# Hybrid convolution, pooling and gated feed-forward block with split-precision matrix products

A Trainium2 kernel in raw Bass, and a series of changes to it. Each change is traced through the code, then its result is given.

Each engine runs one hand-ordered instruction stream, and semaphores are the only order between streams. TensorE makes every product in three passes over high and low float32r parts and writes four PSUM slots of two banks; its jobs ahead of the feed-forward block are numbered in `J`, and `pe_done` counts them. The long convolution is shared: VectorE accumulates some taps, while ScalarE writes tap products into the ring `prod` and Pool adds them into `conv`, counted by `product_done` and `light_step`, until `conv_join` merges both sums. Pool also forms the window sums that VectorE turns into differences, counted by `window_step` and `d_step`. ScalarE makes most high parts and VectorE most of the matching low parts, and `act_hi_done` and `act_lo_done` count the activation parts in the order of `PIECES`.

## The inputs

The reference program's inputs, by name, type and shape:

~~~text
x: float32 [1, 1024, 1024]
norm_mix_g: float32 [1, 1024]
w_in: float32 [1, 1024, 1536]
conv_a_w: float32 [1, 31, 512]
conv_a_b: float32 [1, 512]
ln_a_g: float32 [1, 512]
ln_a_b: float32 [1, 512]
pool_w: float32 [1, 4, 128, 128]
pool_scale: float32 [1, 512]
w_out: float32 [1, 1024, 1024]
norm_ffn_g: float32 [1, 1024]
w_up: float32 [1, 1024, 5632]
conv_f_w: float32 [1, 3, 2816]
conv_f_b: float32 [1, 2816]
w_down: float32 [1, 2816, 1024]
norm_final_g: float32 [1024]
~~~

## The kernel

This version passes the check below. Parts that the changes do not touch are left out, as marked.

~~~python
from contextlib import ExitStack
import concourse.bass as bass
from concourse import mybir
P = 128
BANK = 512
F32 = mybir.dt.float32
F32R = mybir.dt.float32r
ALU = mybir.AluOpType
ACT = mybir.ActivationFunctionType
def hybrid_block(nc, x, norm_mix_g, w_in, conv_a_w, conv_a_b, ln_a_g, ln_a_b, pool_w, pool_scale,
                 w_out, norm_ffn_g, w_up, conv_f_w, conv_f_b, w_down, norm_final_g, out):
    _, SEQ, D = x.shape
    DEPTH, TAPS, D_CONV = conv_a_w.shape
    GROUPS, GDIM = pool_w.shape[1:3]
    D_FF = w_down.shape[1]
    FTAPS = conv_f_w.shape[1]
    WINDOWS = (2, 4, 8, 16)
    EPS = 1e-6
    KT = D // P
    TT = SEQ // P
    HALF = SEQ // 2
    HT = TT // 2
    CT = D_CONV // P
    FT = D_FF // P
    CHUNKS = FT // 2
    W2 = 2 * P
    assert DEPTH == 1 and SEQ == D == 2 * BANK and GDIM == P and GROUPS == CT == 4
    assert FT == 2 * CHUNKS and CHUNKS % 2 == 1 and FTAPS == 3 and KT == TT == 8
    x_rows = x.rearrange("b (m p) d -> p (b m) d", p=P)
# ... lines 30 to 32 left out
    w_up_v = w_up[0].rearrange("(k p) n -> p k n", p=P)
    w_down_v = w_down[0].rearrange("(k p) n -> p k n", p=P)
    pool_w_v = pool_w[0].rearrange("g c d -> c g d")
    counter = [0]
    def jobs(n):
        counter[0] += n
        return list(range(counter[0] - n, counter[0]))
    CONV_SLOT = 3
    SLOT, J = {}, {}
    for key, s in (
            [(("t1", 0), 3), (("t1", 1), 0), (("t1", 2), 1), (("t1", 3), 2), (("t1", 4), 3),
             (("t1", 5), 1), (("t1", 6), 3), (("t1", 7), 1), (("const",), 3)] +
            [(("in", n), (n + 2) % 3) for n in range(2 * CT + 2)] + [(("in", 2 * CT + 2), 0)] +
            [(("ln", 0, 0), 1), (("ln", 0, 1), 2), (("back", 0, 0), 1), (("back", 0, 1), 2), (("in", 2 * CT + 3), 0)] +
            [(("pool", n), 0) for n in range(GROUPS)] +
            [(("out", 0), 1), (("out", 1), 2), (("out", 2), 0), (("t2", 0), 1), (("t2", 1), 1),
             (("ln", 1, 0), 3), (("ln", 1, 1), 0), (("out", 3), 2), (("back", 1, 0), 3), (("back", 1, 1), 0),
             (("out", 4), 1), (("t2", 2), 3), (("t2", 3), 0), (("out", 5), 2), (("t2", 4), 1),
             (("out", 6), 3), (("t2", 5), 2), (("out", 7), 0), (("t2", 6), 3), (("t2", 7), 0)]):
        J[key] = jobs(1)[0]
        SLOT[J[key]] = s
    J_CONST = J["const",]
    J_T1, J_OUT, J_T2 = ([J[kind, m] for m in range(TT)] for kind in ("t1", "out", "t2"))
    J_IN = [J["in", n] for n in range(2 * CT + GROUPS)]
    J_POOL = [J["pool", n] for n in range(GROUPS)]
    J_LN, J_BACK = ([[J[kind, h, b] for b in range(2)] for h in range(2)] for kind in ("ln", "back"))
    F_SLOT = 1
    UPS = 4
    J_FFN = jobs(UPS)[0]
    J_BODY = counter[0]
    BODY = UPS + TT
    SLOT |= {J_FFN + n: (F_SLOT + n) % 4 for n in range(UPS)}
    def up_job(i, r):
        return J_FFN + r if isinstance(i, int) and i == 0 else i * BODY + (J_BODY - BODY + r)
    def down_job(i, m):
        if isinstance(i, int) and i == CHUNKS - 1:
            return J_BODY + i * BODY + m
        return i * BODY + (J_BODY + UPS + m)
    IN_COLS = (0, D_CONV, W2, D_CONV + W2, 2 * D_CONV + W2, 2 * D_CONV)
    OUT_ROWS = (0, 2, 6, 4)
    U_OUT = len(IN_COLS)
    U_FFN = U_OUT + len(OUT_ROWS)
    W_SLOT = (0, 1, 2, 0, 1, 2, 0, 1, 2, 3)
    def ffn_slot(kind, i):
        return 0 if isinstance(i, int) and i == CHUNKS - 1 and kind == "d" else "gvd".index(kind)
    POOL_UNITS = 3
    def half_count(q, t):
        return 2 * t + q + 1 if q < 2 else 2 * q + t + 1
    HI0, LO0 = 2 * U_FFN, 2 * (U_FFN - POOL_UNITS)
    def ffn_half(kind, i, t):
        if kind == "d":
            return 6 * (CHUNKS - 1) + 5 + t if isinstance(i, int) and i == CHUNKS - 1 else i * 6 + (9 + t)
        o = 2 * t + (kind == "v")
        return 1 + o if isinstance(i, int) and i == 0 else i * 6 + (o - 1)
    def raw_loads(q, par):
        return q * 8 + (16 - 8 * par)
    with ExitStack() as ctx:
        def sb(name, shape, dt=F32):
            return ctx.enter_context(nc.sbuf_tensor(name, shape, dt))
        def sem(name):
            return ctx.enter_context(nc.semaphore(name))
        ROWS = TAPS + 4
        BIAS, LN_G, LN_B, SCALE = range(TAPS, ROWS)
        x_sb = sb("x_sb", [P, TT, D])
        act_hi = sb("act_hi", [P, KT, SEQ], F32R)
        act_lo = sb("act_lo", [P, KT, SEQ], F32R)
        raw = sb("raw", [P, 2, 2 * D])
        w_hi = [sb(f"w_hi{s}", [P, 2 * D], F32R) for s in range(3)]
        w_lo = [sb(f"w_lo{s}", [P, 2 * D], F32R) for s in range(3)]
        tmp = sb("tmp", [P, 2, SEQ])
        RING = 8
        prod = sb("prod", [P, RING, HALF])
        ident = sb("ident", [P, P])
        chan = sb("chan", [P, CT, ROWS])
        fchan = sb("fchan", [P, FT, FTAPS + 1])
        inv_count = sb("inv_count", [P, WINDOWS[-1]])
        edge = sb("edge", [P, WINDOWS[-1]])
        eps = sb("eps", [P, 1])
        warm = sb("warm", [P, 1])
        IN, FFN, FINAL, LN = range(4)
        sumsq = sb("sumsq", [P, 3, TT])
        std = sb("std", [P, 4, TT])
        rstd = sb("rstd", [P, 4, TT])
        bn = sb("bn", [P, TT, 6])
        mean_var = sb("mean_var", [P, TT, 2])
        shift = sb("shift", [P, TT])
        with nc.sbuf_tensor("pw_hi", [P, GROUPS, P], F32R) as pw_hi:
            with nc.sbuf_tensor("pw_lo", [P, GROUPS, P], F32R) as pw_lo:
                pass
        gain = sb("gain", [P, D])
        with nc.sbuf_tensor("conv", [P, 2, CT, HALF], F32) as conv:
            with nc.sbuf_tensor("tokens", [P, GROUPS, SEQ], F32) as tokens:
                pass
            with nc.sbuf_tensor("w_hi3", [P, 2 * D], F32R) as w_hi3:
                with nc.sbuf_tensor("w_lo3", [P, 2 * D], F32R) as w_lo3:
                    pass
        gv_hi = sb("gv_hi", [P, 2, 2, SEQ], F32R)
        gv_lo = sb("gv_lo", [P, 2, 2, SEQ], F32R)
        w_hi.append(w_hi3)
        w_lo.append(w_lo3)
        raw_rows = conv[:, 0, 0, :]
        raw_frows = tokens[:, :, :].rearrange("p a b -> p (a b)")[:, 0:D_FF]
        pw_raw = conv[:, 1, 0, :].rearrange("p (g d) -> p g d", g=GROUPS)
        u = x_sb[:, HT:TT, :]
        slot = [ctx.enter_context(nc.psum_tensor(f"slot{s}", [P, 2 * BANK], F32)) for s in range(4)]
        def slot_of(n):
            return slot[SLOT[n]]
# ... lines 140 to 188 left out
        PIECES = ([("t1", m) for m in range(TT)] + [("ya", 0, j) for j in range(CT)] +
# ... lines 190 to 192 left out
        DONE = {piece: n + 1 for n, piece in enumerate(PIECES)}
        LIGHT = {(0, 0): 1, (0, 1): 20, (1, 0): 11, (2, 0): 11, (1, 1): 10, (3, 0): 11, (2, 1): 14, (3, 1): 12}
# ... lines 195 to 200 left out
        WINDOW_STEPS = [sum(2 * (k + 1) for k in range(g, GROUPS)) for g in range(GROUPS)]
        LN_STEPS = 2 * HT + 2
# ... lines 203 to 216 left out
        def half_of(buf, columns, t):
            if columns:
                return buf.rearrange("p (k n) -> p k n", k=KT)[:, :, t * P:(t + 1) * P]
            return buf[:, t * D:(t + 1) * D]
        def whole(buf, columns):
            return buf.rearrange("p (k n) -> p k n", k=KT if columns else 2)
# ... lines 223 to 225 left out
            def load_x(m):
                sp.dma_start(x_sb[:, m, :], x_rows[:, m, :]).then_inc(x_loaded[m], 16)
            def load_gain(src):
                sp.dma_start(gain[:, :], src.broadcast_to([P, D])).then_inc(gain_loaded, 16)
# ... lines 230 to 239 left out
            def load_ffn(kind, i, par):
                if kind == "d":
                    src = w_down_v[:, bass.ds(i * 2, 2), :]
                else:
                    src = w_up_v[:, :, bass.ds(i * W2 + (D_FF if kind == "v" else 0), W2)]
                sp.dma_start(whole(raw[:, par, :], kind != "d"), src).then_inc(raw_loaded[par], 16)
# ... lines 246 to 275 left out
            def body(i, par, last=False):
                sp.wait_ge(lo_done, ffn_half("g", i, 1) + LO0)
                load_ffn("d", i - 1, par)
                if not last:
                    sp.wait_ge(lo_done, ffn_half("v", i, 1) + LO0)
                    load_ffn("g", i + 1, 1 - par)
                    sp.wait_ge(lo_done, ffn_half("d", i - 1, 1) + LO0)
                    load_ffn("v", i + 1, par)
# ... lines 284 to 299 left out
        def _(pool):
            nc.gpsimd.memset(ident[:, :], 0.0).then_inc(ident_ready, 1)
            pool.wait_ge(ident_ready, 1)
            nc.gpsimd.affine_select(out=ident[:, :], in_=ident[:, :], compare_op=ALU.not_equal, fill=1.0,
                                    base=0, pattern=[[-1, P]], channel_multiplier=1).then_inc(ident_ready, 1)
            nc.gpsimd.memset(eps[:, :], EPS).then_inc(small_ready, 1)
            for t in range(WINDOWS[-1]):
                nc.gpsimd.memset(inv_count[:, t:t + 1], 1.0 / (t + 1)).then_inc(small_ready, 1)
            def half_lo(q, t):
                s = W_SLOT[q]
                pool.wait_ge(hi_done, half_count(q, t))
                nc.gpsimd.tensor_tensor(half_of(w_lo[s][:, :], True, t), half_of(raw[:, q % 2, :], True, t),
                                        half_of(w_hi[s][:, :].bitcast(F32), True, t),
                                        ALU.subtract).then_inc(lo_pool_done, 1)
            def windows(g, before):
# ... lines 315 to 320 left out
                for b in range(g + 1):
                    w, dst = 2 ** b, tmp[:, b % 2, :]
                    if b:
                        pool.wait_ge(window_step, before + 2 * b)
                    nc.gpsimd.tensor_tensor(dst[:, w:SEQ], src[:, w:SEQ], src[:, 0:SEQ - w],
                                            ALU.add).then_inc(window_step, 1)
                    nc.gpsimd.tensor_copy(dst[:, 0:w], src[:, 0:w]).then_inc(window_step, 1)
                    src = dst
            def light_taps(j, h, first=1, end=TAPS):
                pool.wait_ge(first_tap_done, light_first[j, h] + 1)
                for s in range(first, min(end, LIGHT[j, h])):
                    n = light_before[j, h] + s - 1
                    pool.wait_ge(product_done, n + 1)
                    if s > 1:
                        pool.wait_ge(light_step, n)
                    dst = conv[:, h, j, (s if h == 0 else 0):HALF]
                    nc.gpsimd.tensor_tensor(dst, dst, prod[:, n % RING, (s if h == 0 else 0):HALF],
                                            ALU.add).then_inc(light_step, 1)
            for t in range(2):
# ... lines 340 to 348 left out
            light_taps(2, 0)
            light_taps(1, 1)
            light_taps(3, 0)
            windows(3, 0)
            windows(2, WINDOW_STEPS[3])
            light_taps(2, 1, 1, 8)
            windows(1, WINDOW_STEPS[2])
            light_taps(2, 1, 8)
            windows(0, WINDOW_STEPS[1])
            light_taps(3, 1)
        @block.scalar
        def _(act):
            def norm_std(row, m):
                n = row * TT + m + 1
                act.wait_ge(squares_done, n - 1)
                squares = (prod[:, 2 * (m % 2):2 * (m % 2) + 2, :].rearrange("p a n -> p (a n)") if row == IN
                           else tmp[:, m % 2, :])
                nc.scalar.activation(squares, x_sb[:, m, :], ACT.Square,
                                     accum_out=sumsq[:, row, m:m + 1]).then_inc(squares_done, 1)
                act.wait_ge(squares_done, n)
                nc.scalar.activation(std[:, row, m:m + 1], sumsq[:, row, m:m + 1], ACT.Sqrt,
                                     bias=eps[:, 0:1], scale=1.0 / D).then_inc(std_done, 1)
            def transposed_hi(n, m):
                act.wait_ge(pe_done, n + 1)
                nc.scalar.activation(act_hi[:, :, m * P:(m + 1) * P],
                                     slot_of(n)[:, :].rearrange("p (k n) -> p k n", k=KT),
                                     ACT.Copy).then_inc(act_hi_done, 1)
            def half_hi(q, t):
                s, columns = W_SLOT[q], q < U_OUT
                nc.scalar.activation(half_of(w_hi[s][:, :], columns, t),
                                     half_of(raw[:, q % 2, :], columns, t), ACT.Copy).then_inc(hi_done, 1)
            def unit_hi(q, last_user=None):
                act.wait_ge(raw_loaded[q % 2], raw_loads(q, q % 2))
                if last_user is not None:
                    act.wait_ge(pe_done, last_user + 1)
                for t in range(2):
                    half_hi(q, t)
            act.wait_ge(small_ready, 1)
            nc.scalar.activation(warm[:, :], eps[:, :], ACT.Sqrt)
            for m in range(TT):
                act.wait_ge(x_loaded[m], 16)
                norm_std(IN, m)
                if m >= 1:
                    transposed_hi(J_T1[m - 1], m - 1)
# ... lines 393 to 398 left out
            nc.scalar.activation(chan[:, :, :], consts[:, 0:CT * ROWS]
                                 .rearrange("p (c r) -> p c r", c=CT), ACT.Copy).then_inc(chan_ready, 1)
            nc.scalar.activation(fchan[:, :, :], consts[:, BANK:BANK + FT * (FTAPS + 1)]
                                 .rearrange("p (c r) -> p c r", c=FT), ACT.Copy).then_inc(chan_ready, 1)
            act.wait_ge(gate_half_done, 1)
            act.wait_ge(pe_done, J_T1[6] + 1)
            nc.scalar.activation(tmp[:, 0, 0:HALF], slot_of(J_IN[1])[:, 0:HALF], ACT.Sigmoid)\
              .then_inc(sig_half_done, 1)
            act.wait_ge(pool_w_loaded, 16)
            act.wait_ge(normed, TT)
            nc.scalar.activation(pw_hi[:, :, :], pw_raw, ACT.Copy).then_inc(pw_done, 1)
            def gate_sigmoid(j):
                n = J_IN[2 * j + 1]
                act.wait_ge(pe_done, n + 1)
                if j >= 2:
                    act.wait_ge(u_done, j - 1)
                a = HALF if j == 0 else 0
                nc.scalar.activation(tmp[:, j % 2, a:SEQ], slot_of(n)[:, a:SEQ], ACT.Sigmoid).then_inc(sig_done, 1)
            def pool_tokens(g):
                n = J_IN[2 * CT + GROUPS - 1 - g]
                act.wait_ge(pe_done, n + 1)
                nc.scalar.activation(tokens[:, g, :], slot_of(n)[:, :], ACT.Copy).then_inc(tokens_ready, 1)
            def light_products(j, h, first=0, end=TAPS):
                if first == 0:
                    if (j, h) == (0, 0):
                        act.wait_ge(u_half_done, 1)
                    else:
                        act.wait_ge(u_done, j + 1)
                    nc.scalar.activation(conv[:, h, j, :], u[:, j, h * HALF:(h + 1) * HALF], ACT.Identity,
                                         scale=chan[:, j, TAPS - 1:TAPS], bias=chan[:, j, BIAS:BIAS + 1])\
                      .then_inc(first_tap_done, 1)
                for s in range(max(first, 1), min(end, LIGHT[j, h])):
                    n = light_before[j, h] + s - 1
                    if n >= RING:
                        act.wait_ge(light_step, n - RING + 1)
                    a = max(h * HALF, s)
                    nc.scalar.activation(prod[:, n % RING, a - h * HALF:HALF], u[:, j, a - s:(h + 1) * HALF - s],
                                         ACT.Copy, scale=chan[:, j, TAPS - 1 - s:TAPS - s]).then_inc(product_done, 1)
            def ln_z(h):
                a = h * HT
                act.wait_ge(ln_step, LN_STEPS * h + 2 * HT)
                nc.scalar.activation(std[:, LN, a:a + HT], mean_var[:, a:a + HT, 1], ACT.Sqrt,
                                     bias=eps[:, 0:1]).then_inc(ln_std_done, 1)
                act.wait_ge(ln_step, LN_STEPS * (h + 1))
                for i in range(HT):
                    bank = slice((i % 2) * BANK, (i % 2 + 1) * BANK)
                    nc.scalar.activation(conv[:, h, i, :], slot_of(J_LN[h][i // 2])[:, bank], ACT.Identity,
                                         bias=shift[:, a + i:a + i + 1],
                                         scale=rstd[:, LN, a + i:a + i + 1]).then_inc(z_done, 1)
            def ln_silu(h):
                for j in range(CT):
                    n = J_BACK[h][j // 2]
                    y = slot_of(n)[:, (j % 2) * BANK:(j % 2 + 1) * BANK]
                    act.wait_ge(pe_done, n + 1)
                    nc.scalar.activation(y, y, ACT.Silu, scale=chan[:, j, LN_G:LN_G + 1],
                                         bias=chan[:, j, LN_B:LN_B + 1]).then_inc(silu_done, 1)
                    act.wait_ge(silu_done, h * CT + j + 1)
                    nc.scalar.activation(act_hi[:, j, h * HALF:(h + 1) * HALF], y,
                                         ACT.Copy).then_inc(act_hi_done, 1)
            unit_hi(2)
            light_products(0, 0)
            gate_sigmoid(0)
            act.wait_ge(pw_done, 2)
            light_products(0, 1, 0, 8)
            unit_hi(3, J_IN[2])
            light_products(0, 1, 8)
            gate_sigmoid(1)
            unit_hi(4, J_IN[3])
            light_products(1, 0)
            gate_sigmoid(2)
            unit_hi(5, J_IN[6])
            light_products(2, 0)
            light_products(1, 1)
            gate_sigmoid(3)
            unit_hi(6, J_IN[7])
            light_products(3, 0)
            pool_tokens(3)
            pool_tokens(2)
            unit_hi(7, J_IN[9])
            light_products(2, 1, 0, 8)
            pool_tokens(1)
            ln_z(0)
            light_products(2, 1, 8, 10)
            ln_silu(0)
            pool_tokens(0)
            def difference_hi(n):
                g = GROUPS - 1 - n
                act.wait_ge(d_step, 3 * (n + 1))
                nc.scalar.activation(act_hi[:, CT + g, :], tokens[:, g, :], ACT.Copy).then_inc(act_hi_done, 1)
            def pool_output(n):
                g = GROUPS - 1 - n
                act.wait_ge(pe_done, J_POOL[n] + 1)
                nc.scalar.activation(act_hi[:, CT + g, :], slot_of(J_POOL[n])[:, :], ACT.Copy,
                                     scale=chan[:, g, SCALE:SCALE + 1]).then_inc(act_hi_done, 1)
            difference_hi(0)
            difference_hi(1)
            difference_hi(2)
            pool_output(0)
            pool_output(1)
            light_products(2, 1, 10)
            difference_hi(3)
            unit_hi(8, J_IN[2 * CT + 3])
            pool_output(2)
            act.wait_ge(act_lo_done, DONE["diff", GROUPS - 1])
            unit_hi(9)
            pool_output(3)
            light_products(3, 1)
            def ffn_hi(kind, i, t, q, par, last_user=None):
                act.wait_ge(raw_loaded[par], raw_loads(q, par))
                if last_user is not None:
                    act.wait_ge(pe_done, last_user + 1)
                nc.scalar.activation(half_of(w_hi[ffn_slot(kind, i)][:, :], kind != "d", t),
                                     half_of(raw[:, par, :], kind != "d", t), ACT.Copy).then_inc(hi_done, 1)
            def t2_std(m):
                act.wait_ge(x1_done, m + 1)
                if m >= 2:
                    act.wait_ge(pe_done, J_T2[m - 2] + 1)
                norm_std(FFN, m)
            t2_std(0)
            t2_std(1)
            transposed_hi(J_T2[0], 0)
            t2_std(2)
            transposed_hi(J_T2[1], 1)
            ln_z(1)
            t2_std(3)
            ln_silu(1)
            transposed_hi(J_T2[2], 2)
            for m in range(HT, TT):
# ... lines 527 to 536 left out
            def body(i, par, first=False, last=False):
# ... lines 538 to 543 left out
                for t in range(2):
# ... lines 545 to 548 left out
                    if not first:
                        act.wait_ge(gv_lo_done, i * 2 + (t - 1))
                    nc.scalar.activation(tmp[:, t, :], slot[(F_SLOT + 2 * t) % 4][:, :], ACT.Identity,
                                         scale=c[:, FTAPS - 1:FTAPS], bias=c[:, FTAPS:FTAPS + 1])\
                      .then_inc(last_tap_done, 1)
                    if not last:
                        ffn_hi("g", i + 1, t, gq, gpar, gate)
                    act.wait_ge(gate_taps, i * 2 + (t + 1))
                    nc.scalar.activation(tmp[:, t, :], tmp[:, t, :], ACT.Silu).then_inc(gate_silu, 1)
                    if not last:
                        ffn_hi("v", i + 1, t, vq, vpar, value)
                    act.wait_ge(gated, i * 2 + (t + 1))
                    nc.scalar.activation(gv_hi[:, par, t, :], tmp[:, t, :], ACT.Copy).then_inc(gv_hi_done, 1)
            body(0, 0, first=True)
            with act.Fori(1, CHUNKS - 2, 2) as i:
# ... lines 564 to 574 left out
        def _(dve):
            def norm_apply(row, m, gains):
                n = row * TT + m + 1
                dve.wait_ge(std_done, n)
                nc.vector.reciprocal(rstd[:, row, m:m + 1], std[:, row, m:m + 1]).then_inc(rstd_done, 1)
                dve.wait_ge(rstd_done, n)
                dve.wait_ge(gain_loaded, 16 * gains)
                if row == FINAL:
                    if m >= 4:
                        dve.wait_ge(stored[m % 4], 16)
                    dst, done = raw[:, m % 4 // 2, (m % 2) * D:(m % 2 + 1) * D], out_ready
                else:
                    dst, done = tmp[:, m % 2, :], normed
                nc.vector.scalar_tensor_tensor(dst, x_sb[:, m, :], rstd[:, row, m:m + 1], gain[:, :],
                                               ALU.mult, ALU.mult).then_inc(done, 1)
            def transposed_lo(n, m, count):
                dve.wait_ge(act_hi_done, count)
                cols = slice(m * P, (m + 1) * P)
                nc.vector.tensor_tensor(act_lo[:, :, cols], slot_of(n)[:, :].rearrange("p (k n) -> p k n", k=KT),
                                        act_hi[:, :, cols].bitcast(F32), ALU.subtract).then_inc(act_lo_done, 1)
            def unit_lo(q):
                s, columns = W_SLOT[q], q < U_OUT
                for t in range(2):
                    dve.wait_ge(hi_done, 2 * q + t + 1)
                    nc.vector.tensor_tensor(half_of(w_lo[s][:, :], columns, t),
                                            half_of(raw[:, q % 2, :], columns, t),
                                            half_of(w_hi[s][:, :].bitcast(F32), columns, t),
                                            ALU.subtract).then_inc(lo_done, 1)
# ... lines 603 to 610 left out
            def one_tap(j, h):
# ... lines 612 to 627 left out
                last_step[j, h] = conv_count[0]
            def conv_join(j, h):
                a = LIGHT[j, h] if h == 0 else 0
                dve.wait_ge(first_tap_done, light_first[j, h] + 1)
                if LIGHT[j, h] > 1:
                    dve.wait_ge(light_step, light_before[j, h] + LIGHT[j, h] - 1)
                dve.wait_ge(conv_step, last_step[j, h])
                nc.vector.tensor_tensor(conv[:, h, j, a:HALF], conv_sum[j, h][:, a:HALF], conv[:, h, j, a:HALF],
                                        ALU.add).then_inc(conv_done[h], 1)
            def conv_taps(*runs):
                for n in range(max(r[2] for r in runs)):
                    for j, h, count in runs:
                        if n < count:
                            one_tap(j, h)
            def make_u(j, half=None):
                dve.wait_ge(sig_half_done if half == 0 else sig_done, j + 1)
                a, e = (0, SEQ) if half is None else (half * HALF, (half + 1) * HALF)
                nc.vector.tensor_tensor(u[:, j, a:e], slot_of(J_IN[2 * j])[:, a:e], tmp[:, j % 2, a:e],
                                        ALU.mult).then_inc(u_half_done if half == 0 else u_done, 1)
            def pool_difference(g):
                n = GROUPS - 1 - g
                w, sums = WINDOWS[g], tmp[:, g % 2, :]
                dve.wait_ge(window_step, WINDOW_STEPS[g])
                dve.wait_ge(small_ready, 1 + WINDOWS[-1])
                if n:
                    dve.wait_ge(d_step, 3 * n)
                nc.vector.tensor_tensor(edge[:, 0:w - 1], sums[:, 0:w - 1], inv_count[:, 0:w - 1],
                                        ALU.mult).then_inc(d_step, 1)
                nc.vector.scalar_tensor_tensor(tokens[:, g, w - 1:SEQ], sums[:, w - 1:SEQ], 1.0 / w,
                                               tokens[:, g, w - 1:SEQ], ALU.mult, ALU.subtract)\
                  .then_inc(d_step, 1)
                dve.wait_ge(d_step, 3 * n + 1)
                nc.vector.tensor_tensor(tokens[:, g, 0:w - 1], edge[:, 0:w - 1], tokens[:, g, 0:w - 1],
                                        ALU.subtract).then_inc(d_step, 1)
            def ln_stats(h):
                a, base = h * HT, LN_STEPS * h
                for i in range(HT):
                    n = J_LN[h][i // 2]
                    dve.wait_ge(pe_done, n + 1)
                    nc.vector.bn_stats(bn[:, a + i, :], slot_of(n)[:, (i % 2) * BANK:(i % 2 + 1) * BANK])\
                      .then_inc(ln_step, 1)
                for i in range(HT):
                    dve.wait_ge(ln_step, base + i + 1)
                    nc.vector.bn_aggr(mean_var[:, a + i, :], bn[:, a + i, :]).then_inc(ln_step, 1)
                dve.wait_ge(ln_std_done, h + 1)
                nc.vector.reciprocal(rstd[:, LN, a:a + HT], std[:, LN, a:a + HT]).then_inc(ln_step, 1)
                dve.wait_ge(ln_step, base + 2 * HT + 1)
                nc.vector.scalar_tensor_tensor(shift[:, a:a + HT], mean_var[:, a:a + HT, 0], -1.0,
                                               rstd[:, LN, a:a + HT], ALU.mult, ALU.mult).then_inc(ln_step, 1)
            def ya_lo(h, first=0, end=CT):
                for j in range(first, end):
                    cols = slice(h * HALF, (h + 1) * HALF)
                    dve.wait_ge(act_hi_done, DONE["ya", h, j])
                    nc.vector.tensor_tensor(act_lo[:, j, cols],
                                            slot_of(J_BACK[h][j // 2])[:, (j % 2) * BANK:(j % 2 + 1) * BANK],
                                            act_hi[:, j, cols].bitcast(F32), ALU.subtract)\
                      .then_inc(act_lo_done, 1)
            def x1(m):
                dve.wait_ge(pe_done, J_OUT[m] + 1)
                if m >= HT:
                    dve.wait_ge(x_loaded[m], 32)
                nc.vector.tensor_tensor(x_sb[:, m, :], x_sb[:, m, :], slot_of(J_OUT[m])[:, :],
                                        ALU.add).then_inc(x1_done, 1)
            def t2_lo(m):
                transposed_lo(J_T2[m], m, DONE["t2", m])
            def difference_lo(n):
                g = GROUPS - 1 - n
                dve.wait_ge(act_hi_done, DONE["diff", n])
                nc.vector.tensor_tensor(act_lo[:, CT + g, :], tokens[:, g, :], act_hi[:, CT + g, :].bitcast(F32),
                                        ALU.subtract).then_inc(act_lo_done, 1)
            def yb_lo(n):
                g = GROUPS - 1 - n
                dve.wait_ge(act_hi_done, DONE["yb", n])
                nc.vector.scalar_tensor_tensor(act_lo[:, CT + g, :], slot_of(J_POOL[n])[:, :],
                                               chan[:, g, SCALE:SCALE + 1], act_hi[:, CT + g, :].bitcast(F32),
                                               ALU.mult, ALU.subtract).then_inc(act_lo_done, 1)
            dve.wait_ge(normed, TT)
            dve.wait_ge(chan_ready, 2)
            make_u(0, 0)
            dve.wait_ge(u_half_done, 1)
            conv_taps((0, 0, 14))
            make_u(0, 1)
            dve.wait_ge(u_done, 1)
            conv_taps((0, 0, 16), (0, 1, 11))
            conv_join(0, 0)
            unit_lo(3)
            make_u(1)
            dve.wait_ge(u_done, 2)
            conv_taps((1, 0, 9))
            conv_join(0, 1)
            unit_lo(4)
            conv_taps((1, 0, 11), (1, 1, 9))
            make_u(2)
            conv_join(1, 0)
            dve.wait_ge(u_done, 3)
            conv_taps((2, 0, 12), (1, 1, 12))
            unit_lo(5)
            make_u(3)
            conv_taps((2, 0, 8))
            conv_join(2, 0)
            dve.wait_ge(u_done, 4)
            conv_taps((3, 0, 20))
            conv_join(1, 1)
            conv_taps((2, 1, 6))
            unit_lo(6)
            conv_join(3, 0)
            conv_taps((2, 1, 5))
            pool_difference(3)
            ln_stats(0)
            conv_taps((2, 1, 6))
            pool_difference(2)
            unit_lo(7)
            conv_taps((3, 1, 6))
            ya_lo(0)
            difference_lo(0)
            difference_lo(1)
            pool_difference(1)
            difference_lo(2)
            yb_lo(0)
            pool_difference(0)
            yb_lo(1)
            difference_lo(3)
            unit_lo(8)
            yb_lo(2)
            unit_lo(9)
            yb_lo(3)
            conv_join(2, 1)
            conv_taps((3, 1, 4))
            x1(0)
            norm_apply(FFN, 0, 2)
            conv_taps((3, 1, 4))
            x1(1)
            norm_apply(FFN, 1, 2)
            conv_taps((3, 1, 5))
            conv_join(3, 1)
            t2_lo(0)
            x1(2)
            norm_apply(FFN, 2, 2)
            t2_lo(1)
            ln_stats(1)
            x1(3)
            norm_apply(FFN, 3, 2)
            ya_lo(1)
# ... lines 771 to 774 left out
            def ffn_lo(kind, i, t, par):
                s = ffn_slot(kind, i)
                dve.wait_ge(hi_done, ffn_half(kind, i, t) + HI0)
                nc.vector.tensor_tensor(half_of(w_lo[s][:, :], kind != "d", t),
                                        half_of(raw[:, par, :], kind != "d", t),
                                        half_of(w_hi[s][:, :].bitcast(F32), kind != "d", t),
                                        ALU.subtract).then_inc(lo_done, 1)
# ... lines 782 to 791 left out
            def gate(i, t):
# ... lines 793 to 796 left out
                for s in (1, 2):
                    if s == 2:
                        dve.wait_ge(gate_one, i * 2 + (t + 1))
                    nc.vector.scalar_tensor_tensor(tmp[:, t, s:SEQ], ps[:, 0:SEQ - s],
                                                   c[:, FTAPS - 1 - s:FTAPS - s], tmp[:, t, s:SEQ],
                                                   ALU.mult, ALU.add).then_inc(gate_one if s == 1 else gate_taps, 1)
            def gate_times_value(i, t):
                dve.wait_ge(gate_silu, i * 2 + (t + 1))
                dve.wait_ge(pe_done, up_job(i, 2 * t + 1) + 1)
                nc.vector.tensor_tensor(tmp[:, t, :], tmp[:, t, :], slot[(F_SLOT + 2 * t + 1) % 4][:, :],
                                        ALU.mult).then_inc(gated, 1)
            def gv_low(i, t, par):
                dve.wait_ge(gv_hi_done, i * 2 + (t + 1))
                nc.vector.tensor_tensor(gv_lo[:, par, t, :], tmp[:, t, :], gv_hi[:, par, t, :].bitcast(F32),
                                        ALU.subtract).then_inc(gv_lo_done, 1)
            def add_down(i, m):
# ... lines 813 to 862 left out
        def _(pe):
            last_in = {}
            def slot_read(n):
                if SLOT[n] in last_in:
                    pe.wait_ge(*read[last_in[SLOT[n]]])
                last_in[SLOT[n]] = n
            def three_passes(out_ap, st, mv, first, last):
                for s, v in ((0, 0), (0, 1), (1, 0)):
                    mm = nc.tensor.matmul(out_ap, st[s], mv[v], start=first and s == v == 0,
                                          stop=last and s == 1)
                return mm
            act = (act_hi, act_lo)
            bank = [slice(0, BANK), slice(BANK, 2 * BANK)]
            def constants():
# ... lines 877 to 882 left out
                R = FTAPS + 1
                for c in range(FT):
                    mm = nc.tensor.transpose(ps[:, BANK + c * R:BANK + (c + 1) * R],
                                             raw_frows[0:R, c * P:(c + 1) * P], ident[0:R, 0:R])
                mm.then_inc(pe_done, 1)
            def transpose_tile(n, m, count):
                slot_read(n)
                pe.wait_ge(normed, count)
                for k in range(KT):
                    mm = nc.tensor.transpose(slot_of(n)[:, k * P:(k + 1) * P], tmp[:, m % 2, k * P:(k + 1) * P],
                                             ident[:, :])
                mm.then_inc(pe_done, 1)
            pe.wait_ge(ident_ready, 2)
            for m in range(HT + 1):
                transpose_tile(J_T1[m], m, m + 1)
            def column_part(ps, s, t, h):
                w = [whole(b[s][:, :], True)[:, :, t * P:(t + 1) * P] for b in (w_hi, w_lo)]
                for k in range(KT):
                    mm = three_passes(ps[:, bank[h]], [b[:, k, :] for b in w],
                                      [a[:, k, bank[h]] for a in act], k == 0, k == KT - 1)
                return mm
            def column_tile(ps, s, t):
                column_part(ps, s, t, 0)
                column_part(ps, s, t, 1).then_inc(pe_done, 1)
            order = [(2 * (j // 2) + b, j % 2) for j in range(CT) for b in range(2)] + [(4, 1), (4, 0), (5, 1), (5, 0)]
            def in_projection(n):
                q, t = order[n]
                slot_read(J_IN[n])
                if q < POOL_UNITS:
                    pe.wait_ge(lo_pool_done, half_count(q, t))
                else:
                    pe.wait_ge(lo_done, 2 * (q - POOL_UNITS) + t + 1)
                column_tile(slot_of(J_IN[n]), W_SLOT[q], t)
# ... lines 916 to 932 left out
            def ln_to_tokens(h):
                pe.wait_ge(conv_done[h], CT)
                for b in range(2):
                    n = J_LN[h][b]
                    slot_read(n)
                    for i in range(2):
                        for j in range(CT):
                            cols = slice((2 * b + i) * P, (2 * b + i + 1) * P)
                            mm = nc.tensor.transpose(slot_of(n)[:, i * BANK + j * P:i * BANK + (j + 1) * P],
                                                     conv[:, h, j, cols], ident[:, :])
                    mm.then_inc(pe_done, 1)
            def ln_back(h):
                pe.wait_ge(z_done, HT * (h + 1))
                for b in range(2):
                    n = J_BACK[h][b]
                    slot_read(n)
                    for jj in range(2):
                        for i in range(HT):
                            at = (2 * b + jj) * P
                            mm = nc.tensor.transpose(slot_of(n)[:, jj * BANK + i * P:jj * BANK + (i + 1) * P],
                                                     conv[:, h, i, at:at + P], ident[:, :])
                    mm.then_inc(pe_done, 1)
            def out_units(m, rs, first=False, last=False):
                n = J_OUT[m]
                if first:
                    slot_read(n)
                cols = slice(m * P, (m + 1) * P)
                for r in rs:
                    q, k0 = U_OUT + r, OUT_ROWS[r]
                    made = ("ya", m // HT, CT - 1) if r < 2 else ("yb", 2 * r - 3)
                    pe.wait_ge(act_lo_done, DONE[made])
                    pe.wait_ge(lo_done, 2 * (q - POOL_UNITS) + 2)
                    for kk in range(2):
                        for h in range(2):
                            mm = three_passes(slot_of(n)[:, bank[h]], [a[:, k0 + kk, cols] for a in act],
                                              [whole(b[W_SLOT[q]][:, :], False)[:, kk, bank[h]] for b in (w_hi, w_lo)],
                                              first and r == rs[0] and kk == 0, last and r == rs[-1] and kk == 1)
                    if m == TT - 1 and r < 2:
                        mm.then_inc(out_used, 1)
                if last:
                    mm.then_inc(pe_done, 1)
            def out_projection(m):
                out_units(m, (0, 1, 2, 3), True, True)
            def t2(m):
                transpose_tile(J_T2[m], m, TT + m + 1)
            for n in range(4, 2 * CT + 3):
# ... lines 979 to 986 left out
            def pool_product(n):
                g = GROUPS - 1 - n
                slot_read(J_POOL[n])
                pe.wait_ge(act_lo_done, DONE["diff", n])
                for h in range(2):
                    mm = three_passes(slot_of(J_POOL[n])[:, bank[h]], (pw_hi[:, g, :], pw_lo[:, g, :]),
                                      [a[:, CT + g, bank[h]] for a in act], True, True)
                mm.then_inc(pe_done, 1)
            out_units(0, (0, 1), first=True)
# ... lines 996 to 1006 left out
            out_projection(2)
            t2(0)
            out_units(3, (0, 1), first=True)
            t2(1)
            out_units(3, (2,))
            ln_to_tokens(1)
# ... lines 1013 to 1024 left out
            def up(i, t, kind):
                r = 2 * t + (kind == "v")
                if isinstance(i, int) and i == 1:
                    pe.wait_ge(gate_taps if kind == "g" else gated, t + 1)
                else:
                    pe.wait_ge(x_added, i * TT + (r + UPS - 2 * TT + 1))
                pe.wait_ge(lo_done, ffn_half(kind, i, t) + LO0)
                column_tile(slot[(F_SLOT + r) % 4], ffn_slot(kind, i), t)
# ... lines 1033 to 1053 left out
            def body(i, par):
                for t in range(2):
                    up(i, t, "g")
                    up(i, t, "v")
                down(i - 1, 1 - par)
            pe.wait_ge(act_lo_done, DONE["t2", HT - 1])
            for r, kind in enumerate("gv"):
                slot_read(J_FFN + r)
# ... lines 1062 to 1066 left out
            column_part(slot_of(J_FFN + 2), ffn_slot("g", 0), 1, 0)
            pe.wait_ge(act_lo_done, DONE["t2", TT - 1])
            for r, kind in enumerate("gvg"):
                column_part(slot_of(J_FFN + r), ffn_slot(kind, 0), r // 2, 1).then_inc(pe_done, 1)
# ... lines 1071 to 1081 left out
_INS = ["x", "norm_mix_g", "w_in", "conv_a_w", "conv_a_b", "ln_a_g", "ln_a_b", "pool_w", "pool_scale",
        "w_out", "norm_ffn_g", "w_up", "conv_f_w", "conv_f_b", "w_down", "norm_final_g"]
def kernel(**inputs):
# ... lines 1085 to 1090 left out
    for name in _INS:
        a = np.ascontiguousarray(inputs[name])
        arrays[f"in_{name}"] = a
        args.append(nc.dram_tensor(f"in_{name}", a.shape, mybir.dt.from_np(a.dtype), kind="ExternalInput").ap())
    out = nc.dram_tensor("out_0", inputs["x"].shape, F32, kind="ExternalOutput").ap()
# ... lines 1096 to 1099 left out
~~~

## The check

Each version is built for the chip and then run in the instruction-level simulator with its race detector on. The run must end, and the outputs must be finite and agree with the reference within bounds. A version can fail by a data race (a PSUM bank conflict among them), a semaphore race, a deadlock, NaN or inf, wrong values, a read of memory that it has not written, or a refusal by the build. The simulator fills memory that was never written with NaN and refuses most reads of bytes that still belong to an earlier tile.

## Change 1, to the kernel above

~~~diff
--- before.py
+++ after.py
@@ -100,7 +100,8 @@
         w_hi = [sb(f"w_hi{s}", [P, 2 * D], F32R) for s in range(3)]
         w_lo = [sb(f"w_lo{s}", [P, 2 * D], F32R) for s in range(3)]
         tmp = sb("tmp", [P, 2, SEQ])
-        RING = 8
+        z_sb = sb("z_sb", [P, 2, SEQ])
+        RING = 4
         prod = sb("prod", [P, RING, HALF])
         ident = sb("ident", [P, P])
         chan = sb("chan", [P, CT, ROWS])
@@ -361,8 +362,7 @@
             def norm_std(row, m):
                 n = row * TT + m + 1
                 act.wait_ge(squares_done, n - 1)
-                squares = (prod[:, 2 * (m % 2):2 * (m % 2) + 2, :].rearrange("p a n -> p (a n)") if row == IN
-                           else tmp[:, m % 2, :])
+                squares = (z_sb if row == IN else tmp)[:, m % 2, :]
                 nc.scalar.activation(squares, x_sb[:, m, :], ACT.Square,
                                      accum_out=sumsq[:, row, m:m + 1]).then_inc(squares_done, 1)
                 act.wait_ge(squares_done, n)
@@ -442,7 +442,7 @@
                 act.wait_ge(ln_step, LN_STEPS * (h + 1))
                 for i in range(HT):
                     bank = slice((i % 2) * BANK, (i % 2 + 1) * BANK)
-                    nc.scalar.activation(conv[:, h, i, :], slot_of(J_LN[h][i // 2])[:, bank], ACT.Identity,
+                    nc.scalar.activation(z_sb[:, i // 2, bank], slot_of(J_LN[h][i // 2])[:, bank], ACT.Identity,
                                          bias=shift[:, a + i:a + i + 1],
                                          scale=rstd[:, LN, a + i:a + i + 1]).then_inc(z_done, 1)
             def ln_silu(h):
@@ -491,18 +491,23 @@
                 nc.scalar.activation(act_hi[:, CT + g, :], slot_of(J_POOL[n])[:, :], ACT.Copy,
                                      scale=chan[:, g, SCALE:SCALE + 1]).then_inc(act_hi_done, 1)
             difference_hi(0)
+            pool_tokens(1)
+            light_products(2, 1, 0, 8)
+            ln_silu(0)
             difference_hi(1)
+            pool_tokens(0)
+            pool_output(0)
+            light_products(2, 1, 8)
             difference_hi(2)
-            pool_output(0)
             pool_output(1)
-            light_products(2, 1, 10)
+            light_products(3, 1, 0, 4)
             difference_hi(3)
             unit_hi(8, J_IN[2 * CT + 3])
             pool_output(2)
             act.wait_ge(act_lo_done, DONE["diff", GROUPS - 1])
             unit_hi(9)
             pool_output(3)
-            light_products(3, 1)
+            light_products(3, 1, 4)
             def ffn_hi(kind, i, t, q, par, last_user=None):
                 act.wait_ge(raw_loaded[par], raw_loads(q, par))
                 if last_user is not None:
@@ -716,26 +721,25 @@
             conv_taps((1, 0, 9))
             conv_join(0, 1)
             unit_lo(4)
-            conv_taps((1, 0, 11), (1, 1, 9))
+            conv_taps((1, 0, 11), (1, 1, 11))
+            conv_join(1, 0)
             make_u(2)
-            conv_join(1, 0)
             dve.wait_ge(u_done, 3)
-            conv_taps((2, 0, 12), (1, 1, 12))
+            conv_taps((2, 0, 10), (1, 1, 10))
             unit_lo(5)
+            conv_taps((2, 0, 10))
+            conv_join(1, 1)
+            conv_join(2, 0)
             make_u(3)
-            conv_taps((2, 0, 8))
-            conv_join(2, 0)
             dve.wait_ge(u_done, 4)
-            conv_taps((3, 0, 20))
-            conv_join(1, 1)
-            conv_taps((2, 1, 6))
+            conv_taps((3, 0, 20), (2, 1, 6))
             unit_lo(6)
             conv_join(3, 0)
             conv_taps((2, 1, 5))
             pool_difference(3)
-            ln_stats(0)
             conv_taps((2, 1, 6))
             pool_difference(2)
+            ln_stats(0)
             unit_lo(7)
             conv_taps((3, 1, 6))
             ya_lo(0)
@@ -948,9 +952,9 @@
                     slot_read(n)
                     for jj in range(2):
                         for i in range(HT):
-                            at = (2 * b + jj) * P
+                            at = (i % 2) * BANK + (2 * b + jj) * P
                             mm = nc.tensor.transpose(slot_of(n)[:, jj * BANK + i * P:jj * BANK + (i + 1) * P],
-                                                     conv[:, h, i, at:at + P], ident[:, :])
+                                                     z_sb[:, i // 2, at:at + P], ident[:, :])
                     mm.then_inc(pe_done, 1)
             def out_units(m, rs, first=False, last=False):
                 n = J_OUT[m]
~~~

The change adds `z_sb` for the squares and normalised tokens, sets `RING` to 4, inserts and moves ScalarE calls around `difference_hi`, and reorders VectorE's convolution work. Two things are to be checked: whether the `act_hi_done` increments still come in the order that `PIECES` gives, and whether each `pool_tokens`, `light_products` and `ln_silu` step is issued exactly once over the whole ScalarE stream.

`PIECES` opens with eight `t1` pieces and four `ya` pieces of half 0, so `ln_silu(0)` owns `act_hi_done` counts 9 to 12. The earlier calls `pool_tokens(1)`, `ln_silu(0)` and `pool_tokens(0)` are untouched. Behind `difference_hi(0)`, count 13, the inserted `ln_silu(0)` adds 14 to 17 for pieces already counted, so the order is broken.

The inserted `pool_tokens(1)` stands before that call and is met first. It rewrites `tokens[:, 1, :]` and waits only for `pe_done`, which the first call already awaited. Pool's `windows(1, WINDOW_STEPS[2])` sums that row. ScalarE's last `light_step` wait, for product 9 of tile (2, 1) with `RING` 4, covers five adds; Pool has adds 6 and 7 to make before that window. `difference_hi(0)` waits for `d_step` 3, which rests on `windows(3, 0)`.

Engines synchronise only through semaphores, as the Trainium skill's "Trainium Architecture — The Big Picture" states. None orders this write behind Pool's reads, so it races with them.

Verdict: it fails with a data race.

Result: the version failed with a data race.

~~~text
RaceCondition: Single-core race (core 0)
WRITE(tokens) without proper synchronization with prior op READ(tokens) which is Pool instruction #111, but this WRITE is only synchronized with Pool instructions through #108.
Prior Instruction I-470 :  PL TensorTensor wait:S[d_step]>=6 out=[dt.float32@tmp_set+1:[[2048, 128], [1, 1023]]] in=[dt.float32@tokens_set+1025:[[4096, 128], [1, 1023]], dt.float32@tokens_set+1024:[[4096, 128], [1, 1023]]] op=AluOpType.add  update:S[window_step]++1
Current Instruction I-820 : ACT Activation wait:S[pe_done]>=20 out=[dt.float32@tokens_set+1024:[[4096, 128], [1, 1024]]] in=[dt.float32@slot0_set:[[1024, 128], [1, 1024]], 0, 1, 0] func=ActivationFunctionType.Copy  update:S[tokens_ready]++1
~~~

## Change 2, to the kernel above

~~~diff
--- before.py
+++ after.py
@@ -100,7 +100,8 @@
         w_hi = [sb(f"w_hi{s}", [P, 2 * D], F32R) for s in range(3)]
         w_lo = [sb(f"w_lo{s}", [P, 2 * D], F32R) for s in range(3)]
         tmp = sb("tmp", [P, 2, SEQ])
-        RING = 8
+        z_sb = sb("z_sb", [P, 2, SEQ])
+        RING = 4
         prod = sb("prod", [P, RING, HALF])
         ident = sb("ident", [P, P])
         chan = sb("chan", [P, CT, ROWS])
~~~

The change allocates a buffer `z_sb` that no instruction uses yet and cuts `RING`, and with it `prod`, from eight slots to four. Two things are to be checked: whether the slices of `prod` that `norm_std` takes for its squares lie inside four slots, and whether every `light_step` wait for `n - RING + 1` can be met by Pool adds that need no later ScalarE instruction.

`norm_std` takes `prod[:, 2 * (m % 2):2 * (m % 2) + 2, :]`: slots 0 and 1 for even `m`, slots 2 and 3 for odd `m`. Two slots of 512 hold the 1024 elements of a row, so four slots suffice. The 8 KiB per partition that `prod` gives up is what `z_sb` takes.

Product `n` waits for `light_step` `n - 3`, so for add `n - 4`, the reader of its slot. The product that this add reads is an earlier one, so what remains is the work ahead of the add on Pool. For tile (2, 1), products 5 to 7 need adds 1 to 3, behind `windows(3, 0)` and `windows(2, WINDOW_STEPS[3])`. Their tokens come from `pool_tokens(3)` and `pool_tokens(2)`, issued before these products, and `pool_difference(3)` rests on earlier ScalarE calls.

Products 8 to 11 need adds 4 to 7, all in `light_taps(2, 1, 1, 8)`. Products 12 and 13 need adds 8 and 9, behind `windows(1, WINDOW_STEPS[2])`, which `difference_hi(2)` has already awaited through `d_step` 9. `difference_hi(3)` likewise covers `windows(0, WINDOW_STEPS[1])` before `light_products(3, 1)`.

Verdict: it passes the check.

Result: the version passed the check.

## Change 3, to the kernel above

~~~diff
--- before.py
+++ after.py
@@ -716,34 +716,33 @@
             conv_taps((1, 0, 9))
             conv_join(0, 1)
             unit_lo(4)
-            conv_taps((1, 0, 11), (1, 1, 9))
+            conv_taps((1, 0, 11), (1, 1, 11))
+            conv_join(1, 0)
             make_u(2)
-            conv_join(1, 0)
             dve.wait_ge(u_done, 3)
-            conv_taps((2, 0, 12), (1, 1, 12))
+            conv_taps((2, 0, 10), (1, 1, 10))
             unit_lo(5)
+            conv_taps((2, 0, 10))
+            conv_join(1, 1)
+            conv_join(2, 0)
             make_u(3)
-            conv_taps((2, 0, 8))
-            conv_join(2, 0)
             dve.wait_ge(u_done, 4)
-            conv_taps((3, 0, 20))
-            conv_join(1, 1)
-            conv_taps((2, 1, 6))
+            conv_taps((3, 0, 20), (2, 1, 6))
             unit_lo(6)
             conv_join(3, 0)
-            conv_taps((2, 1, 5))
+            conv_taps((2, 1, 8))
             pool_difference(3)
             ln_stats(0)
-            conv_taps((2, 1, 6))
+            difference_lo(0)
+            unit_lo(7)
             pool_difference(2)
-            unit_lo(7)
-            conv_taps((3, 1, 6))
             ya_lo(0)
-            difference_lo(0)
             difference_lo(1)
             pool_difference(1)
+            conv_taps((2, 1, 3))
+            yb_lo(0)
+            conv_join(2, 1)
             difference_lo(2)
-            yb_lo(0)
             pool_difference(0)
             yb_lo(1)
             difference_lo(3)
@@ -751,8 +750,7 @@
             yb_lo(2)
             unit_lo(9)
             yb_lo(3)
-            conv_join(2, 1)
-            conv_taps((3, 1, 4))
+            conv_taps((3, 1, 10))
             x1(0)
             norm_apply(FFN, 0, 2)
             conv_taps((3, 1, 4))
~~~

The change reorders VectorE's taps, joins and low-part subtractions, with `difference_lo(0)` before `ya_lo(0)`, `yb_lo(0)` before `difference_lo(2)`, and `conv_join(2, 1)` earlier. Two things are to be checked: whether the `act_lo_done` increments come in the order that `PIECES` gives, and whether `conv_join(2, 1)` can get its `light_step` count without any VectorE instruction behind it.

`PIECES` opens with eight `t1` pieces and four `ya` pieces of half 0, so `DONE["ya", 0, CT - 1]` is 12. VectorE now issues `difference_lo(0)` before `ya_lo(0)`, and it takes count 9. The four subtractions of `ya_lo(0)` give 10 to 13. `out_units(0, (0, 1), first=True)` waits for 12, which the third one reaches. Its `lo_done` waits, 8 and 10, are covered by `unit_lo(7)`, issued before `ya_lo(0)`. For `r` 1, with `k0` 2 and `kk` 1, it reads `act_lo[:, 3, cols]`, which the fourth subtraction writes. Nothing orders that read behind count 13, so it races with the write.

`yb_lo(0)` ahead of `difference_lo(2)` breaks the order of `PIECES` too: ScalarE keeps `difference_hi(2)` before `pool_output(0)`, but `yb_lo(0)` now supplies the count `DONE["diff", 2]`. Count 12 is reached first.

`conv_join(2, 1)` needs products 10 to 13, behind `difference_hi(2)`. Its `d_step` 9 comes from `pool_difference(1)`, ahead of the join, so `d_step` closes no circle.

Verdict: it fails with a data race.

Result: the version failed with a data race.

~~~text
RaceCondition: Single-core race (core 0)
READ(act_lo) without proper synchronization with prior op WRITE(act_lo) which is DVE instruction #202, but this READ is only synchronized with DVE instructions through #201.
Prior Instruction I-1726 : DVE TensorTensor wait:S[act_hi_done]>=12 out=[dt.float32r@act_lo_set+3072:[[8192, 128], [1, 512]]] in=[dt.float32@slot2_set+512:[[1024, 128], [1, 512]], dt.float32@act_hi_set+3072:[[8192, 128], [1, 512]]] op=AluOpType.subtract  update:S[act_lo_done]++1
Current Instruction I-3298 :  PE Matmult out=[dt.float32@slot1_set:[[1024, 128], [1, 512]]] in=[dt.float32r@w_hi1_set+1024:[[2048, 128], [1, 512]], dt.float32r@act_lo_set+3072:[[8192, 128], [1, 128]]] start_tensor_calc=False stop_tensor_calc=False tile_size=(128, 128) tile_position=(0, 0) 
~~~

## Change 4, on top of change 2

~~~diff
--- before.py
+++ after.py
@@ -45,9 +45,9 @@
             [(("in", n), (n + 2) % 3) for n in range(2 * CT + 2)] + [(("in", 2 * CT + 2), 0)] +
             [(("ln", 0, 0), 1), (("ln", 0, 1), 2), (("back", 0, 0), 1), (("back", 0, 1), 2), (("in", 2 * CT + 3), 0)] +
             [(("pool", n), 0) for n in range(GROUPS)] +
-            [(("out", 0), 1), (("out", 1), 2), (("out", 2), 0), (("t2", 0), 1), (("t2", 1), 1),
-             (("ln", 1, 0), 3), (("ln", 1, 1), 0), (("out", 3), 2), (("back", 1, 0), 3), (("back", 1, 1), 0),
-             (("out", 4), 1), (("t2", 2), 3), (("t2", 3), 0), (("out", 5), 2), (("t2", 4), 1),
+            [(("out", 0), 1), (("out", 1), 2), (("out", 2), 0), (("t2", 0), 1), (("out", 3), 2), (("t2", 1), 1),
+             (("ln", 1, 0), 3), (("ln", 1, 1), 0), (("out", 4), 1), (("back", 1, 0), 3), (("back", 1, 1), 0),
+             (("out", 5), 2), (("t2", 2), 3), (("t2", 3), 0), (("t2", 4), 1),
              (("out", 6), 3), (("t2", 5), 2), (("out", 7), 0), (("t2", 6), 3), (("t2", 7), 0)]):
         J[key] = jobs(1)[0]
         SLOT[J[key]] = s
@@ -362,8 +362,7 @@
             def norm_std(row, m):
                 n = row * TT + m + 1
                 act.wait_ge(squares_done, n - 1)
-                squares = (prod[:, 2 * (m % 2):2 * (m % 2) + 2, :].rearrange("p a n -> p (a n)") if row == IN
-                           else tmp[:, m % 2, :])
+                squares = (z_sb if row == IN else tmp)[:, m % 2, :]
                 nc.scalar.activation(squares, x_sb[:, m, :], ACT.Square,
                                      accum_out=sumsq[:, row, m:m + 1]).then_inc(squares_done, 1)
                 act.wait_ge(squares_done, n)
@@ -443,7 +442,7 @@
                 act.wait_ge(ln_step, LN_STEPS * (h + 1))
                 for i in range(HT):
                     bank = slice((i % 2) * BANK, (i % 2 + 1) * BANK)
-                    nc.scalar.activation(conv[:, h, i, :], slot_of(J_LN[h][i // 2])[:, bank], ACT.Identity,
+                    nc.scalar.activation(z_sb[:, i // 2, bank], slot_of(J_LN[h][i // 2])[:, bank], ACT.Identity,
                                          bias=shift[:, a + i:a + i + 1],
                                          scale=rstd[:, LN, a + i:a + i + 1]).then_inc(z_done, 1)
             def ln_silu(h):
@@ -717,26 +716,25 @@
             conv_taps((1, 0, 9))
             conv_join(0, 1)
             unit_lo(4)
-            conv_taps((1, 0, 11), (1, 1, 9))
+            conv_taps((1, 0, 11), (1, 1, 11))
+            conv_join(1, 0)
             make_u(2)
-            conv_join(1, 0)
             dve.wait_ge(u_done, 3)
-            conv_taps((2, 0, 12), (1, 1, 12))
+            conv_taps((2, 0, 10), (1, 1, 10))
             unit_lo(5)
+            conv_taps((2, 0, 10))
+            conv_join(1, 1)
+            conv_join(2, 0)
             make_u(3)
-            conv_taps((2, 0, 8))
-            conv_join(2, 0)
             dve.wait_ge(u_done, 4)
-            conv_taps((3, 0, 20))
-            conv_join(1, 1)
-            conv_taps((2, 1, 6))
+            conv_taps((3, 0, 20), (2, 1, 6))
             unit_lo(6)
             conv_join(3, 0)
             conv_taps((2, 1, 5))
             pool_difference(3)
-            ln_stats(0)
             conv_taps((2, 1, 6))
             pool_difference(2)
+            ln_stats(0)
             unit_lo(7)
             conv_taps((3, 1, 6))
             ya_lo(0)
@@ -949,9 +947,9 @@
                     slot_read(n)
                     for jj in range(2):
                         for i in range(HT):
-                            at = (2 * b + jj) * P
+                            at = (i % 2) * BANK + (2 * b + jj) * P
                             mm = nc.tensor.transpose(slot_of(n)[:, jj * BANK + i * P:jj * BANK + (i + 1) * P],
-                                                     conv[:, h, i, at:at + P], ident[:, :])
+                                                     z_sb[:, i // 2, at:at + P], ident[:, :])
                     mm.then_inc(pe_done, 1)
             def out_units(m, rs, first=False, last=False):
                 n = J_OUT[m]
~~~

The change renumbers the output, `t2` and second-half layer-norm jobs, puts the input squares and `ln_z` results in `z_sb`, and reorders VectorE's convolution work. Two things are to be checked: whether `ln_back` reads each `z_sb` block where `ln_z` wrote it, before its next overwrite, and whether TensorE's `pe_done` increments come in the order of the new job numbers.

`ln_z` puts block `i` in `z_sb[:, i // 2, bank]`, starting at `(i % 2) * BANK`. `ln_back` reads row `i // 2` from `(i % 2) * BANK + (2 * b + jj) * P`, inside that block. `ln_silu(0)` waits for both `J_BACK[0]` jobs before ScalarE reaches `ln_z(1)`, so the overwrite is ordered.

The new list makes `("out", 4)` job 37, ahead of `("back", 1, 0)` 38 and `("back", 1, 1)` 39. TensorE's calls are not renumbered with it: `t2(1)` and `ln_to_tokens(1)` still precede the end of output 3, and the old list, which these calls follow, has `("out", 4)` next after both back jobs. When `ln_back(1)` ends, `pe_done` is therefore 39.

`ln_silu(1)` at `j` 2 waits for 40. The next increment is output 4's, and `out_units` first waits for `DONE["ya", 1, CT - 1]`. `ya_lo(1)` at `j` 2 waits for the `act_hi_done` increment of that same ScalarE step. ScalarE waits for TensorE, TensorE for VectorE, and VectorE for ScalarE.

Verdict: it deadlocks.

Result: the version deadlocked.

~~~text
DeadlockException: Deadlock detected!
simulate(): machine quiescent with 12 timeline(s) still parked — deadlock:
  Core 0: DVE waits for ACT, ACT waits for PE, PE waits for DVE.
  The program has branches, so an instruction said to be still to come may never run.
  Core 0: DVE is stuck at I-1876 (TensorTensor, kernel.py:681): act_hi_done (Sem129) is 24 and must be >= 25. ACT I-917 (Activation, kernel.py:456) would add 1, but comes 1 instruction after I-915, where ACT is stuck; 7 more instructions would add to it.
  Core 0: ACT is stuck at I-915 (Activation, kernel.py:453): pe_done (Sem119) is 39 and must be >= 40. PE I-3681 (Matmult, kernel.py:870) would add 1, but comes 25 instructions after I-3655, where PE is stuck; 93 more instructions would add to it.
  Core 0: PE is stuck at I-3655 (EventSemaphore, just before kerne
~~~

## Change 5, on top of change 2

~~~diff
--- before.py
+++ after.py
@@ -443,7 +443,7 @@
                 act.wait_ge(ln_step, LN_STEPS * (h + 1))
                 for i in range(HT):
                     bank = slice((i % 2) * BANK, (i % 2 + 1) * BANK)
-                    nc.scalar.activation(conv[:, h, i, :], slot_of(J_LN[h][i // 2])[:, bank], ACT.Identity,
+                    nc.scalar.activation(z_sb[:, i // 2, bank], slot_of(J_LN[h][i // 2])[:, bank], ACT.Identity,
                                          bias=shift[:, a + i:a + i + 1],
                                          scale=rstd[:, LN, a + i:a + i + 1]).then_inc(z_done, 1)
             def ln_silu(h):
@@ -717,26 +717,25 @@
             conv_taps((1, 0, 9))
             conv_join(0, 1)
             unit_lo(4)
-            conv_taps((1, 0, 11), (1, 1, 9))
+            conv_taps((1, 0, 11), (1, 1, 11))
+            conv_join(1, 0)
             make_u(2)
-            conv_join(1, 0)
             dve.wait_ge(u_done, 3)
-            conv_taps((2, 0, 12), (1, 1, 12))
+            conv_taps((2, 0, 10), (1, 1, 10))
             unit_lo(5)
+            conv_taps((2, 0, 10))
+            conv_join(1, 1)
+            conv_join(2, 0)
             make_u(3)
-            conv_taps((2, 0, 8))
-            conv_join(2, 0)
             dve.wait_ge(u_done, 4)
-            conv_taps((3, 0, 20))
-            conv_join(1, 1)
-            conv_taps((2, 1, 6))
+            conv_taps((3, 0, 20), (2, 1, 6))
             unit_lo(6)
             conv_join(3, 0)
             conv_taps((2, 1, 5))
             pool_difference(3)
-            ln_stats(0)
             conv_taps((2, 1, 6))
             pool_difference(2)
+            ln_stats(0)
             unit_lo(7)
             conv_taps((3, 1, 6))
             ya_lo(0)
@@ -949,9 +948,9 @@
                     slot_read(n)
                     for jj in range(2):
                         for i in range(HT):
-                            at = (2 * b + jj) * P
+                            at = (i % 2) * BANK + (2 * b + jj) * P
                             mm = nc.tensor.transpose(slot_of(n)[:, jj * BANK + i * P:jj * BANK + (i + 1) * P],
-                                                     conv[:, h, i, at:at + P], ident[:, :])
+                                                     z_sb[:, i // 2, at:at + P], ident[:, :])
                     mm.then_inc(pe_done, 1)
             def out_units(m, rs, first=False, last=False):
                 n = J_OUT[m]
~~~

The change has `ln_z` write to `z_sb` instead of `conv`, has `ln_back` read from there, and reorders VectorE's taps, joins and `ln_stats(0)`. Two things are to be checked: whether `ln_back` reads each `z_sb` block where `ln_z` wrote it, before the second half overwrites it, and whether the joins now before `make_u(2)` and `make_u(3)` can get their `light_step` counts without those calls.

`ln_z` writes block `i` to `z_sb[:, i // 2, bank]`, which starts at `(i % 2) * BANK`. `ln_back` reads row `i // 2` at `(i % 2) * BANK + (2 * b + jj) * P`; the four 128-column reads cover the 512 columns written. `z_done` `HT * (h + 1)` holds the reads behind the writes. `ln_silu(0)` waits for `pe_done` of both `J_BACK[0]` jobs, and `ln_z(1)` follows it on ScalarE, so the overwrite comes after the reads.

`conv_join(1, 0)` needs the products of `light_products(1, 0)`, which wait for `u_done` 2, given by `make_u(1)`. `conv_join(1, 1)` and `conv_join(2, 0)` need `light_products(1, 1)`, on `u_done` 2, and `light_products(2, 0)`, on `u_done` 3 from `make_u(2)`, which precedes them. Both stand before `gate_sigmoid(3)` on ScalarE, and `light_taps(2, 0)` and `light_taps(1, 1)` lead on Pool. `unit_hi(5, J_IN[6])` ahead of them needs slot 2, last read by `gate_sigmoid(1)`.

Tap totals stay 20 for (1, 0), 21 for (1, 1) and 20 for (2, 0), complete before each join. `ln_stats(0)` now stands behind `pool_difference(2)`, which needs `windows(2, WINDOW_STEPS[3])`; the tokens of that window come from `pool_tokens(2)`, ahead of `ln_z(0)` on ScalarE, so this order closes no circle.

Verdict: it passes the check.

Result: the version passed the check.

## Change 6, to the kernel above

~~~diff
--- before.py
+++ after.py
@@ -475,10 +475,10 @@
             pool_tokens(3)
             pool_tokens(2)
             unit_hi(7, J_IN[9])
-            light_products(2, 1, 0, 8)
+            light_products(2, 1, 0, 5)
             pool_tokens(1)
             ln_z(0)
-            light_products(2, 1, 8, 10)
+            light_products(2, 1, 5, 7)
             ln_silu(0)
             pool_tokens(0)
             def difference_hi(n):
@@ -491,6 +491,7 @@
                 nc.scalar.activation(act_hi[:, CT + g, :], slot_of(J_POOL[n])[:, :], ACT.Copy,
                                      scale=chan[:, g, SCALE:SCALE + 1]).then_inc(act_hi_done, 1)
             difference_hi(0)
+            light_products(2, 1, 7, 8)
             difference_hi(1)
             difference_hi(2)
             pool_output(0)
~~~

The change re-cuts ScalarE's early `light_products(2, 1)` calls into three shorter ranges, the last of them behind `difference_hi(0)`. Two things are to be checked: whether the ranges together with `light_products(2, 1, 10)` issue every step below `LIGHT[2, 1]` exactly once, and whether `light_taps(2, 1, 1, 8)` can wait for its last `product_done` without holding up what `ln_silu(0)` and `difference_hi(0)` need.

The three early calls issue steps 0 to 4, 5 to 6, and 7; `light_products(2, 1, 10)` issues 10 to 13. Steps 8 and 9 are in no call. Tile (2, 1) gets 11 products, while Pool makes 13 adds.

The last product that `light_taps(2, 1, 1, 8)` awaits stands behind `difference_hi(0)`. That call needs `d_step` 3 from `pool_difference(3)`, whose `windows(3, 0)` precedes these taps on Pool, and `ln_silu(0)` waits for TensorE. So the first seven adds are made.

`light_taps(2, 1, 8)` goes by count. Products 10 to 13 release adds 8 to 11, of which 8 and 9 read `prod` slots that still hold older products; those are wrong values, which stop no engine. Add 12 needs a twelfth product. ScalarE's next one is in `light_products(3, 1)`, behind `difference_hi(3)`, which waits for `d_step` 12. `pool_difference(0)` must raise it from 9 and waits for `window_step` 20. Pool gives 19 and 20 in `windows(0, WINDOW_STEPS[1])`, behind add 12. Pool waits for ScalarE, ScalarE for VectorE, and VectorE for Pool.

Verdict: it deadlocks.

Result: the version deadlocked.

~~~text
DeadlockException: Deadlock detected!
simulate(): machine quiescent with 6 timeline(s) still parked — deadlock:
  Core 0: PL waits for ACT, ACT waits for DVE, DVE waits for PL.
  The program has branches, so an instruction said to be still to come may never run.
  Core 0: PL is stuck at I-489 (EventSemaphore, just before kernel.py:337): product_done (Sem137) is 69 and must be >= 70. ACT I-844 (Activation, kernel.py:435) would add 1, but comes 10 instructions after I-828, where ACT is stuck; 10 more instructions would add to it.
  Core 0: ACT is stuck at I-828 (Activation, kernel.py:487): d_step (Sem145) is 9 and must be >= 12. DVE I-1757 (TensorTensor, kernel.py:655) would add 1, but comes 1 instruction after I-1756, where DVE is stuck; 2 more instructions would add to it.
[cut]
~~~

## Change 7, on top of change 5

~~~diff
--- before.py
+++ after.py
@@ -362,8 +362,7 @@
             def norm_std(row, m):
                 n = row * TT + m + 1
                 act.wait_ge(squares_done, n - 1)
-                squares = (prod[:, 2 * (m % 2):2 * (m % 2) + 2, :].rearrange("p a n -> p (a n)") if row == IN
-                           else tmp[:, m % 2, :])
+                squares = (z_sb if row == IN else tmp)[:, m % 2, :]
                 nc.scalar.activation(squares, x_sb[:, m, :], ACT.Square,
                                      accum_out=sumsq[:, row, m:m + 1]).then_inc(squares_done, 1)
                 act.wait_ge(squares_done, n)
~~~

The change has `norm_std` put the input-norm squares in `z_sb` instead of `prod`, while the FFN norm keeps using `tmp`. Two things are to be checked: whether the `squares_done` waits order the squares of tiles `m` and `m + 2`, which share a half of `z_sb`, and whether `ln_z(0)` writes to `z_sb` only after the last input square has completed.

For the input norm `row` is 0 and `n` is `m + 1`. `act.wait_ge(squares_done, n - 1)` stands before each Square, so the Square of tile `m + 2` starts only at `m + 2` increments. Each earlier Square adds one, and the Trainium skill's "PSUM — Partial Sum Buffer" page says that an increment attached to an engine instruction fires on its completion. The Square of tile `m` has therefore finished with `z_sb[:, m % 2, :]`, whose `SEQ` of 1024 equals `D`. Nothing reads the squares themselves; only `accum_out` is used.

`norm_std` then waits for `squares_done` `n` before its Sqrt. For tile 7 that is 8, so ScalarE passes the loop `for m in range(TT)` only when all eight Squares have completed. `ln_z(0)` comes later on the same stream, so its writes meet no pending square. `ln_back(0)` reads `z_sb` only after `z_done` reaches `HT`, and only `ln_z` adds to that count. The other norm rows still use `tmp`, and `prod` is left to the tap products.

Verdict: it passes the check.

Result: the version passed the check.

## Change 8, to the kernel above

~~~diff
--- before.py
+++ after.py
@@ -491,11 +491,16 @@
                 nc.scalar.activation(act_hi[:, CT + g, :], slot_of(J_POOL[n])[:, :], ACT.Copy,
                                      scale=chan[:, g, SCALE:SCALE + 1]).then_inc(act_hi_done, 1)
             difference_hi(0)
+            pool_tokens(1)
+            light_products(2, 1, 0, 8)
+            ln_silu(0)
             difference_hi(1)
+            pool_tokens(0)
+            pool_output(0)
+            light_products(2, 1, 8)
             difference_hi(2)
-            pool_output(0)
             pool_output(1)
-            light_products(2, 1, 10)
+            light_products(3, 1, 0, 4)
             difference_hi(3)
             unit_hi(8, J_IN[2 * CT + 3])
             pool_output(2)
~~~

The change inserts `pool_tokens`, `light_products` and `ln_silu(0)` calls among ScalarE's `difference_hi` calls and moves `pool_output(0)` before `difference_hi(2)`. Two things are to be checked: whether each `pool_tokens`, `light_products` and `ln_silu` step is issued exactly once over the whole ScalarE stream, and whether the `act_hi_done` increments come in the order that `PIECES` gives.

ScalarE's untouched calls before `difference_hi(0)` already include `light_products(2, 1, 0, 8)`, `pool_tokens(1)`, `light_products(2, 1, 8, 10)`, `ln_silu(0)` and `pool_tokens(0)`. The diff issues these steps again. The second `light_products(2, 1, 0, 8)` starts at `first` 0, so its `ACT.Identity` rewrites `conv[:, 1, 2, :]` and waits only for `u_done` 3.

Pool's `light_taps(2, 1, 1, 8)` adds into that slice seven times. ScalarE's last `light_step` wait, for product 9 with `RING` 8, covers one of them. `difference_hi(0)` waits for `d_step` 3, which rests on `windows(3, 0)`, ahead of those adds. Adds 2 to 7 are unordered against the rewrite, which races with them and wipes out sums. The repeated `pool_tokens(1)` is likewise unordered against `windows(1, WINDOW_STEPS[2])`, but Pool comes to that only behind its seven adds.

`difference_hi(0)` gives `act_hi_done` 13, and the inserted `ln_silu(0)` then adds 14 to 17 for pieces that `PIECES` numbers 9 to 12. That order is broken too, behind the rewrite on ScalarE.

Verdict: it fails with a data race.

Result: the version failed with a data race.

~~~text
RaceCondition: Single-core race (core 0)
WRITE(conv) without proper synchronization with prior op WRITE(conv) which is Pool instruction #109, but this WRITE is only synchronized with Pool instructions through #104.
Prior Instruction I-464 :  PL TensorTensor wait:S[light_step]>=63 out=[dt.float32@conv_set+3072:[[4096, 128], [1, 512]]] in=[dt.float32@conv_set+3072:[[4096, 128], [1, 512]], dt.float32@prod_set+3584:[[4096, 128], [1, 512]]] op=AluOpType.add  update:S[light_step]++1
Current Instruction I-818 : ACT Activation wait:S[u_done]>=3 out=[dt.float32@conv_set+3072:[[4096, 128], [1, 512]]] in=[dt.float32@x_sb_set+6656:[[8192, 128], [1, 512]], dt.float32@chan_set+101:[[140, 128], [1, 1]], dt.float32@chan_set+100:[[140, 128], [1, 1]], 0] func=ActivationFunctionType.Identity  update:S[first_tap_done]++1
~~~
